# A change to a kernel

A Trainium2 kernel in Tile. Each change is traced through the code before it is run; then its result is given, and at the end why.

## The inputs

From the reference program:

~~~python
D_MODEL = 1024
BATCH = 1
SEQ = 1024
DEPTH = 2
CHUNK = 64
D_MIX = D_MODEL
D_RET = D_MIX // 2
D_SB = D_MIX - D_RET
RET_HEADS = 4
RET_HEAD_DIM = D_RET // RET_HEADS
SB_HEADS = 8
SB_HEAD_DIM = D_SB // SB_HEADS
Q_BLOCK = 128
ROPE_BASE = 10000.0
EPS = 1e-6
ADA_SCALE = 0.2
SPLIT_SIZES = [D_RET] * 4 + [D_SB] * 4
D_IN = sum(SPLIT_SIZES)
kernel_name = "hybrid_retention_stickbreaking_block"
_drawn_inputs = setup_inputs
def setup_inputs(seed: int = 0) -> dict:
    key = jax.random.key(seed)
    ks = jax.random.split(key, 8)
    f32 = jnp.float32
    x = jax.random.normal(ks[0], (BATCH, SEQ, D_MODEL), f32)
    c = jax.random.normal(ks[1], (BATCH, D_MODEL), f32)
    norm_g = 1.0 + 0.02 * jax.random.normal(ks[2], (DEPTH, D_MODEL), f32)
    w_ada = jax.random.normal(ks[3], (DEPTH, D_MODEL, 3 * D_MODEL), f32) * (ADA_SCALE * D_MODEL ** -0.5)
    b_ada = 0.02 * jax.random.normal(ks[4], (DEPTH, 3 * D_MODEL), f32)
    w_in = jax.random.normal(ks[5], (DEPTH, D_MODEL, D_IN), f32) * (D_MODEL ** -0.5)
    w_out = jax.random.normal(ks[6], (DEPTH, D_MIX, D_MODEL), f32) * (D_MIX ** -0.5)
    final_g = 1.0 + 0.02 * jax.random.normal(ks[7], (D_MODEL,), f32)
    return {"x": x, "c": c, "norm_g": norm_g, "w_ada": w_ada, "b_ada": b_ada,
            "w_in": w_in, "w_out": w_out, "final_g": final_g}
def setup_inputs(seed=0):
    import zlib
    import numpy as np
    out = dict(_drawn_inputs(seed))
    spreads = {}
    factors = {'norm_g': 8.0, 'b_ada': 3.616, 'final_g': 2.861}
    for name, (base, spread) in spreads.items():
        noise = np.random.default_rng([zlib.crc32(name.encode()), seed]).standard_normal(out[name].shape)
        drawn = base * np.exp(spread * noise) if base else spread * noise
        out[name] = __import__('jax').numpy.asarray(drawn.astype(out[name].dtype))
    for name, factor in factors.items():
        out[name] = (out[name] * factor).astype(out[name].dtype)
    return out
~~~

## The kernel

This version passes the check below. Parts that the changes do not touch are left out, as marked.

~~~python
import math
from contextlib import ExitStack
import numpy as np
import concourse.bass as bass
import concourse.tile as tile
from concourse import mybir
from concourse._compat import with_exitstack
from concourse.masks import make_identity
F16 = mybir.dt.float16
BF16 = mybir.dt.bfloat16
F32 = mybir.dt.float32
AF = mybir.ActivationFunctionType
ALU = mybir.AluOpType
PSUM = bass.MemoryType.PSUM
DRAM = bass.MemoryType.DRAM
P = 128
S = 1024
D = 1024
DEPTH = 2
NK = D // P
NT = S // P
CH = 512
EPS = 1e-6
WS = 256.0
DS = 1.0 / WS
AS = 256.0
VS = 16.0
RS = 2.0 ** -10
# ... lines 29 to 33 left out
    same = (i[:, None] // 64) == (i[None, :] // 64)
# ... lines 35 to 44 left out
def rotary_constants():
    f = np.float32
    inv = (f(10000.0) ** (-np.arange(64, dtype=f) / f(64))).astype(f)
    ang = (np.arange(S, dtype=f)[:, None] * inv[None, :]).astype(f)
    cs = np.stack([np.cos(ang.astype(np.float64)), np.sin(ang.astype(np.float64))]) * DS
    return np.ascontiguousarray(
        cs.astype(f).reshape(2, NT, P, 64).transpose(2, 1, 0, 3)
    )
MASK, COLS, BDEC = retention_constants()
class Engine:
    def __init__(self, flow, kind, real):
        self.flow, self.kind, self.real = flow, kind, real
    def __getattr__(self, name):
        real = getattr(self.real, name)
        def run(*args, **kw):
            real(*args, **kw)
            outs = [kw.get("out", args[0] if args else None)]
            ins = [a for a in (*args[0 if "out" in kw else 1:], *(v for k, v in kw.items() if k != "out"))
                   if isinstance(a, bass.AP)]
            outs += [kw["accum_out"]] if "accum_out" in kw else []
            self.flow.note(self.kind, name, outs, ins)
        return run
class Flow:
    def __init__(self):
        self.clock = dict(pe=0.0, act=0.0, dve=0.0, pool=0.0, sp=0.0, dma=0.0)
        self.streams = []
        self.done = {}
        self.ready = {}
        self.used = {}
# ... lines 74 to 81 left out
    def ring(self, tile, tag, bufs):
        r = self.rings.setdefault(tag, [])
        if len(r) >= bufs:
            self.used[tile.tensor.name] = self.last.get(r[-bufs], 0.0)
        r.append(tile.tensor.name)
        return tile
    def price(self, kind, name, outs, ins):
        n = outs[0].free_size()
        if kind == "pe":
# ... lines 91 to 94 left out
            rows, cols = ins[0].shape[0], outs[0].shape[0]
            turn = 97 * (self.shape not in (None, (rows, cols)))
            self.shape = rows, cols
            if 64 in (rows, cols):
# ... lines 99 to 126 left out
    def issue(self, name, outs, ins):
        if name == "dma_start_transpose":
            return 1290
        if outs[0].space == DRAM:
            return 365
        return 480 if ins[0].space == DRAM else 600
    def part(self, a):
        name = a.tensor.name
        return (name, a.offset // self.grain.get(name, 1)) if name in self.big else name
    def note(self, kind, name, outs, ins):
# ... lines 137 to 150 left out
        for a in (*ins, *outs):
            if a.space == PSUM:
                self.bank.setdefault(a.tensor.name, {})[kind] = e
            self.last[a.tensor.name] = max(self.last.get(a.tensor.name, 0.0), e)
            if a.tensor.name not in self.big:
                self.used[a.tensor.name] = max(self.used.get(a.tensor.name, 0.0), e)
        e += dict(pe=220, act=180, dve=220, pool=150, dma=960)[kind]
        for a in outs:
            self.ready[self.part(a)] = max(self.ready.get(self.part(a), 0.0), e)
        self.end = e
    def mark(self, key):
        self.done[key] = self.end
    def spawn(self, rank, gen, needs=(), room=None, eng=None, slack=0):
        self.n += 1
        self.streams.append([rank, self.n, gen, needs, room, eng, slack, self.clock["pe"]])
    def lift(self, gen, rank):
        for s in self.streams:
            if s[2] is gen:
                s[0] = rank
    def at(self, s):
        rank, n, gen, needs, room, eng, slack, t = s
        if room is not None and not room():
            return None
        for k in needs:
            if isinstance(k, bass.AP):
                if self.part(k) not in self.ready:
                    return None
                t = max(t, self.ready[self.part(k)] + slack)
            elif k in self.done:
                t = max(t, self.done[k] + slack)
            else:
                return None
        if eng == "pe":
            t += SLACK
        elif eng is not None:
            t = max(t, self.clock[eng] - 300)
        return t
    def run(self):
        while self.streams:
            can = [(t, s) for t, s in ((self.at(s), s) for s in self.streams) if t is not None]
            if not can:
                raise RuntimeError("no stream can go on: " + "; ".join(
                    f"{s[2].__name__} {[k for k in s[3] if isinstance(k, tuple)]}" for s in self.streams))
# ... lines 194 to 206 left out
class Slots:
    def __init__(self, flow, pool, bufs):
        self.flow, self.pool, self.bufs = flow, pool, bufs
    def tile(self, shape, dtype, tag, name, bufs=None):
        bufs = bufs or self.bufs
        return self.flow.ring(self.pool.tile(shape, dtype, tag=tag, bufs=bufs, name=name), tag, bufs)
class Room:
    def __init__(self, n):
        self.n = n
    def has(self, n=1):
        return lambda: self.n >= n
DRAIN, NORM, FEED, ADAPT, ATTEND, SPARE, MAIN, WARM = range(8)
LATER = 400
LOADED = 400
SLACK = 400
@with_exitstack
def trunk(ctx: ExitStack, tc, x, c, norm_g, w_ada, b_ada, w_in, w_out, final_g,
          rot, rmask, rcols, out):
    nc = tc.nc
    flow = Flow()
    pe, act, dve, pool, sp = (Engine(flow, k, e) for k, e in (
        ("pe", nc.tensor), ("act", nc.scalar), ("dve", nc.vector), ("pool", nc.gpsimd), ("dma", nc.sync)))
    const = ctx.enter_context(tc.tile_pool(name="const", bufs=1))
    big = Slots(flow, ctx.enter_context(tc.tile_pool(name="big", bufs=1)), 1)
    wk = Slots(flow, ctx.enter_context(tc.tile_pool(name="wk", bufs=2)), 2)
    ps = Slots(flow, ctx.enter_context(tc.tile_pool(name="ps", bufs=2, space=PSUM)), 2)
    dram = ctx.enter_context(tc.tile_pool(name="dram", bufs=1, space=DRAM))
# ... lines 234 to 239 left out
    def f4(name):
        return wk.tile([P, 1024], F32, tag="f4", bufs=N4, name=name)
    def f2(name, tag="f2", bufs=4):
        return wk.tile([P, 512], F32, tag=tag, bufs=bufs, name=name)
    def bank(name, tag="g", bufs=5):
        return ps.tile([P, 512], F32, tag=tag, bufs=bufs, name=name)
    def take(n=1):
        yield (), roomg.has(n)
        roomg.n -= n
    def apart(tile):
        flow.big.add(tile.tensor.name)
        return tile
    ident = const.tile([P, P], F32, name="ident")
    make_identity(nc, ident)
    own = const.tile([P, S], BF16, name="own")
    pool.memset(own[:, :S - P], 0.0)
    dve.tensor_copy(own[:, S - P:], ident)
    ones = const.tile([P, P], F32, name="ones")
    pool.memset(ones, 1.0)
    nhalf = const.tile([P, 1], F32, name="nhalf")
# ... lines 260 to 262 left out
    x1 = dram.tile([NT, P, D], F32, name="x1")
    x2 = dram.tile([NT, P, D], F32, name="x2")
    def first_tile(t):
        xt = f4("xt")
        sp.dma_start(out=xt, in_=x_v[t])
        return xt
    first_x = [first_tile(t) for t in range(4)]
    room4.n -= 4
    c_sb = const.tile([P, NK], F32, name="c_sb")
    sp.dma_start(out=c_sb, in_=c.rearrange("o (p k) -> (o p) k", k=NK))
    rows = wk.tile([64, P], F32, tag="f2", bufs=4, name="rows")
    sp.dma_start(out=rows[0:48], in_=b_ada.rearrange("l (r q) -> (l r) q", q=P))
    sp.dma_start(out=rows[48:64], in_=norm_g.rearrange("l (r q) -> (l r) q", q=P))
    rcols_sb = const.tile([P, 8], F32, name="rcols_sb")
    sp.dma_start(out=rcols_sb, in_=rcols)
    c_act = const.tile([P, NK], F32, name="c_act")
    act.activation(c_act, c_sb, AF.Sigmoid)
    dve.tensor_mul(c_act, c_act, c_sb)
    bg = const.tile([P, 64], F32, name="bg")
# ... lines 282 to 287 left out
    shs = [const.tile([P, NK], F32, name=f"sh{l}") for l in range(DEPTH)]
    s1s = [const.tile([P, NK], F32, name=f"s1{l}") for l in range(DEPTH)]
    gates = {}
    def staged(srcs, use, ahead=2):
        sts = []
        for k in range(len(srcs)):
            while len(sts) < min(k + ahead + 1, len(srcs)):
                if len(sts) > k and not roomst.n:
                    break
                yield (), roomst.has()
                roomst.n -= 1
                st = f2("wst", "wst", 4)
                src = srcs[len(sts)]
                dst = st if len(src.shape) == 2 else st.rearrange("p (s q) -> p s q", s=4)
                sp.dma_start(out=dst, in_=src)
                sts.append(st)
            yield [sts[k]], None, "dve", LOADED
            yield from use(k, sts[k])
            flow.mark(("read", sts[k].tensor.name))
            freed(sts[k])
    def ada_half(l, third, hf):
        yield (), roomt.has()
        roomt.n -= 1
        acc = f2("acc")
        src = w_ada[l].rearrange("(p k) f -> p k f", k=NK)
        f0 = third * D + hf * 512
        def use(k, st):
            if k == 0:
                dve.tensor_scalar(acc, st, c_act[:, 0:1], None, op0=ALU.mult)
            else:
                dve.scalar_tensor_tensor(out=acc, in0=st, scalar=c_act[:, k:k + 1], in1=acc,
                                         op0=ALU.mult, op1=ALU.add)
            yield ()
        yield from staged([src[:, k, f0:f0 + 512] for k in range(NK)], use, 1)
        yield [acc]
        return acc
    def modulation(l):
        for third, m in ((1, s1s[l]), (0, shs[l])):
            for hf in range(2):
                acc = yield from ada_half(l, third, hf)
                yield from take()
                pt = bank("pm")
                for k in range(4):
                    pe.matmul(pt[:, k:k + 1], acc[:, k * P:(k + 1) * P], ones[:, 0:1],
                              start=True, stop=True)
                roomt.n += 1
                c0 = l * 24 + third * 8 + hf * 4
                yield [pt]
                dve.tensor_add(m[:, hf * 4:hf * 4 + 4], pt[:, :4], bg[:, c0:c0 + 4])
                roomg.n += 1
            if third == 1:
                dve.tensor_mul(m, m, bg[:, 48 + l * 8:48 + l * 8 + 8])
        flow.mark(("mod", l))
    def gate_rows(l):
        gate = wk.tile([P, D], F32, tag="gate", bufs=1, name="gate")
        sp.dma_start(out=gate, in_=b_ada[l:l + 1, 2 * D:3 * D].broadcast_to([P, D]))
        for hf in range(2):
            acc = yield from ada_half(l, 2, hf)
            yield from take()
            pt = bank("pg")
            pe.matmul(pt, ones, acc, start=True, stop=True)
            roomt.n += 1
            gs = gate[:, hf * 512:(hf + 1) * 512]
            yield [pt]
            dve.tensor_add(gs, pt, gs)
            roomg.n += 1
        gates[l] = gate
        flow.mark(("gate", l))
    sums = apart(bank("sums", "av", 1))
    def summed(pt, ks, third):
        m = (shs, s1s)[third][0]
        kk = slice(ks[0], ks[-1] + 1)
        dve.tensor_add(m[:, kk], pt[:, 0:len(ks)], bg[:, third * 8:third * 8 + 8][:, kk])
        if third:
            dve.tensor_mul(m[:, kk], m[:, kk], bg[:, 48:56][:, kk])
        for k in ks:
            flow.mark(("first", third, k))
    def first_columns(acc, ks, third):
        pt = sums[:, 8 * third + ks[0]:8 * third + ks[-1] + 1]
        yield ()
        for i in range(len(ks)):
            pe.matmul(pt[:, i:i + 1], acc[:, i * P:(i + 1) * P], ones[:, 0:1], start=True, stop=True)
        yield [pt]
        summed(pt, ks, third)
    def first_direct(ks, st, third):
        pt = sums[:, 8 * third + ks[0]:8 * third + ks[-1] + 1]
        yield ()
        for i in range(len(ks)):
            for r in range(NK):
                pe.matmul(pt[:, i:i + 1], st[:, r, i * P:(i + 1) * P], c_act[:, r:r + 1],
                          start=(r == 0), stop=(r == NK - 1))
        yield [pt]
        summed(pt, ks, third)
    def first_scale(ks, scale):
        yield (), roomt.has()
        roomt.n -= 1
        two = f2("acc").rearrange("p (a f) -> p a f", a=2)[:, :, 0:len(ks) * P]
        for r in range(NK):
            yield [scale], None, "dve"
            acc = two[:, r % 2]
            if r < 2:
                dve.tensor_scalar(acc, scale[:, r], c_act[:, r:r + 1], None, op0=ALU.mult)
            else:
                dve.scalar_tensor_tensor(out=acc, in0=scale[:, r], scalar=c_act[:, r:r + 1], in1=acc,
                                         op0=ALU.mult, op1=ALU.add)
        acc = two[:, 0]
        dve.tensor_add(acc, acc, two[:, 1])
        yield [acc]
        yield from first_columns(acc, ks, 1)
        roomt.n += 1
    def first_shift(ks, shift):
        def products():
            for r in range(NK):
                yield (), None, "act"
                act.mul(shift[:, r], shift[:, r], c_act[:, r:r + 1])
                flow.mark(("product", ks[0], r))
        flow.spawn(FEED, products(), [shift])
        for r in range(1, NK):
            yield [shift[:, 0], shift[:, r], ("product", ks[0], r)], None, "pool"
            pool.tensor_tensor(out=shift[:, 0], in0=shift[:, 0], in1=shift[:, r], op=ALU.add)
        yield [shift]
        yield from first_columns(shift[:, 0], ks, 0)
    def adapt(l):
        yield from gate_rows(l)
        if l + 1 < DEPTH:
            yield from modulation(l + 1)
    def rstd_of(xt):
        yield (), roomt.has(), "act"
        roomt.n -= 1
        junk = wk.tile([P, D], BF16, tag="f2", bufs=4, name="junk")
        ss = wk.tile([P, 1], F32, tag="ss", bufs=4, name="ss")
        act.activation(junk, xt, AF.Square, accum_out=ss)
        roomt.n += 1
        yield [ss]
        ms = wk.tile([P, 1], F32, tag="ms", bufs=4, name="ms")
        pool.tensor_scalar(ms, ss, 1.0 / D, EPS, op0=ALU.mult, op1=ALU.add)
        r = wk.tile([P, 1], F32, tag="rs", bufs=4, name="rs")
        pool.tensor_tensor(out=r, in0=ms, in1=nhalf[:, 0:1], op=ALU.pow)
        yield [r]
        return r
    def normalised(xt):
        r = yield from rstd_of(xt)
        act.mul(xt, xt, r[:, 0:1])
    H = {}
    def h_chunk(l, ch, xns, i, n):
        if ch == 0 and i == 0:
            H[l] = (apart(big.tile([P, NK, S], F16, tag="hh", name="hh")),
                    apart(big.tile([P, NK, S], F16, tag="hl", name="hl")))
        hh, hl = H[l]
        for k in range(i, NK, n):
            yield [*xns, ("mod", l)], roomt.has(), "dve"
            roomt.n -= 1
            yield from take()
            pt = bank("pht")
            for j in range(4):
                pe.transpose(pt[:, j * P:(j + 1) * P], xns[j][:, k * P:(k + 1) * P], ident)
            h32 = f2("h32")
            yield [pt]
            dve.tensor_scalar(h32, pt, s1s[l][:, k:k + 1], shs[l][:, k:k + 1],
                              op0=ALU.mult, op1=ALU.add)
            sl = slice(ch * CH, (ch + 1) * CH)
            roomg.n += 1
            flow.spawn(DRAIN, h_parts(l, ch, k, sl, h32), [h32])
        if not ch:
            room4.n += 4 / n
        else:
            room4.n += 2 / n
            roomq.n += 1 / n
    def turned(ch, xns, xT):
        for k in range(NK):
            yield xns, roomg.has()
            roomg.n -= 1
            pt = bank("xt")
            for j in range(4):
                pe.transpose(pt[:, j * P:(j + 1) * P], xns[j][:, k * P:(k + 1) * P], ident)
            flow.spawn(DRAIN, kept(ch, k, pt, xT), [pt])
        if not ch:
            room4.n += 4
        else:
            room4.n += 2
            roomq.n += 1
    def kept(ch, k, pt, xT):
        ts = slice(ch * CH, (ch + 1) * CH)
        if k % 2:
            act.copy(xT[:, k, ts], pt)
        else:
            dve.tensor_copy(xT[:, k, ts], pt)
        roomg.n += 1
        yield [xT[:, k, ts], ("first", 0, k), ("first", 1, k)], roomt.has()
        roomt.n -= 1
        hh, hl = H[0]
        scale, shift = s1s[0][:, k:k + 1], shs[0][:, k:k + 1]
        h32 = f2("h32")
        pool.tensor_scalar(h32, xT[:, k, ts], scale, shift, op0=ALU.mult, op1=ALU.add)
        act.activation(hh[:, k, ts], xT[:, k, ts], AF.Identity, scale=scale, bias=shift)
        yield [h32, hh[:, k, ts]]
        dve.tensor_sub(hl[:, k, ts], h32, hh[:, k, ts])
        flow.mark(("h", 0, ch, k))
        roomt.n += 1
    def h_parts(l, ch, k, sl, h32):
        hh, hl = H[l]
        act.copy(hh[:, k, sl], h32)
        yield [hh[:, k, sl]]
        dve.tensor_sub(hl[:, k, sl], h32, hh[:, k, sl])
        flow.mark(("h", l, ch, k))
        roomt.n += 1
    W = {}
    def weight(g):
        w = apart(wk.tile([P, 2, 512], F16, tag="w", bufs=NW, name="w"))
        W.setdefault(g, []).append(w)
    def split(g, k, st):
        w = W[g][k]
        act.mul(w[:, 0], st, WS)
        yield [w[:, 0]], None, "dve", LATER
        dve.scalar_tensor_tensor(out=w[:, 1], in0=st, scalar=WS, in1=w[:, 0],
                                 op0=ALU.mult, op1=ALU.subtract)
        flow.mark(("w", g, k))
        flow.mark(("read", st.tensor.name))
        freed(st)
    def freed(st):
        flow.spawn(DRAIN, again(), [("read", st.tensor.name)])
    def again():
        roomst.n += 1
        yield ()
    def feed():
        for g, pieces in groups[1:]:
            for k in range(NK):
                yield (), lambda: roomw.n and roomst.n
                roomw.n -= 1
                roomst.n -= 1
                weight(g)
                st = f2("wst", "wst", 4)
                src = pieces(k)
                sp.dma_start(out=st if len(src.shape) == 2 else st.rearrange("p (s q) -> p s q", s=4), in_=src)
                flow.spawn(FEED, split(g, k, st), [st], None, "dve", LOADED)
    def in_pieces(l, first, off):
        src = w_in[l].rearrange("(k p) (s q) -> k p s q", p=P, s=8)
        return lambda k: src[k][:, first:first + 4, off:off + P]
    def out_pieces(l, hf):
        src = w_out[l].rearrange("(k p) f -> k p f", p=P)
        return lambda k: src[k][:, hf * 512:(hf + 1) * 512]
    groups = []
    for l in range(DEPTH):
        for i in range(4):
            groups.append((("P", l, i), in_pieces(l, 4, i * P)))
            groups.append((("R", l, i), in_pieces(l, 0, i * P)))
        for hf in range(2):
            groups.append((("O", l, hf), out_pieces(l, hf)))
    def three(acc, ah, al, bh, bl, keys, last=False):
        for k in range(NK):
            yield keys(k), None, "pe"
            pe.matmul(acc, ah(k), bh(k), start=(k == 0), stop=False)
            pe.matmul(acc, ah(k), bl(k), start=False, stop=False)
            pe.matmul(acc, al(k), bh(k), start=False, stop=(k == NK - 1))
            roomw.n += last
    Y = {}
    def y_of(l):
        if l not in Y:
            Y[l] = apart(big.tile([P, NK, NT, 2, P], F16, tag="y", name="y"))
        return Y[l]
    Q = {}
    def stick_project(l, p):
        hh, hl = H[l]
        g = ("P", l, p)
        yield [("w", g, 0)], lambda: roomq.n >= 1 and roomv.n
        roomq.n -= 1
        roomv.n -= 1
        w = W[g]
        qk = [apart(wk.tile([P, 2, S], F16, tag="qk", bufs=4, name=name)) for name in "qk"]
        vt = [apart(wk.tile([P, 2, 4, P], F16, tag="vt", bufs=4, name=f"vt{j}")) for j in range(2)]
        sgs = [None, None]
        Q[l, p] = qk, vt, sgs
        def project(col, ch, last=False):
            acc = bank("acc", "pj", 2)
            cs = slice(col * P, (col + 1) * P)
            ts = slice(ch * CH, (ch + 1) * CH)
            yield from three(acc, lambda k: w[k][:, 0, cs], lambda k: w[k][:, 1, cs],
                             lambda k: hh[:, k, ts], lambda k: hl[:, k, ts],
                             lambda k: [("w", g, k), ("h", l, ch, k)], last)
            return acc
        def queries(col, ch, acc, mine):
            t, ts = qk[col], slice(ch * CH, (ch + 1) * CH)
            act.mul(t[:, 0, ts], acc, DS)
            yield [t[:, 0, ts]]
            dve.scalar_tensor_tensor(out=t[:, 1, ts], in0=acc, scalar=DS, in1=t[:, 0, ts],
                                     op0=ALU.mult, op1=ALU.subtract)
            roomg.n += mine
            flow.mark(("qk"[col], l, p, ch))
        def values(ch, acc, mine):
            yield (), roomfl.has()
            roomfl.n -= 1
            fl = wk.tile([P, 2, CH], F16, tag="fl", bufs=1, name="fl")
            act.mul(fl[:, 0], acc, DS)
            yield [fl]
            dve.scalar_tensor_tensor(out=fl[:, 1], in0=acc, scalar=DS, in1=fl[:, 0],
                                     op0=ALU.mult, op1=ALU.subtract)
            roomg.n += mine
            yield [fl]
            sp.dma_start_transpose(out=vt[ch].rearrange("p a j e -> p (a j) e"),
                                   in_=fl.rearrange("p a t -> p (a t)"))
            flow.mark(("v", l, p, ch))
            yield [("v", l, p, ch)]
            roomfl.n += 1
        def gates_of(ch, acc, mine):
            yield (), roomt.has()
            roomt.n -= 1
            sig = f2("sig")
            act.activation(sig, acc, AF.Sigmoid, scale=DS)
            sg = y_of(l)[:, 4 + p, 4 * ch:4 * ch + 4].rearrange("p t a q -> p (t a q)").bitcast(F32)
            yield [sig]
            dve.scalar_tensor_tensor(out=sg, in0=acc, scalar=DS, in1=sig, op0=ALU.mult, op1=ALU.mult)
            roomg.n += mine
            sgs[ch] = sg
            roomt.n += 1
            flow.mark(("sg", l, p, ch))
        def drain(col, ch, acc, mine=0):
            f = (lambda: queries(col, ch, acc, mine), lambda: queries(col, ch, acc, mine),
                 lambda: values(ch, acc, mine), lambda: gates_of(ch, acc, mine))[col]
            flow.spawn(DRAIN, f(), [acc])
        def begin(ch, cols, accs, mine):
            for k in range(NK):
                for col, acc in zip(cols, accs):
                    yield [("w", g, k), ("h", l, ch, k)], None, "pe"
                    cs, ts = slice(col * P, (col + 1) * P), slice(ch * CH, (ch + 1) * CH)
                    pe.matmul(acc, w[k][:, 0, cs], hh[:, k, ts], start=(k == 0), stop=False)
                    pe.matmul(acc, w[k][:, 0, cs], hl[:, k, ts], start=False, stop=False)
                    pe.matmul(acc, w[k][:, 1, cs], hh[:, k, ts], start=False, stop=(k == NK - 1))
            for col, acc, m in zip(cols, accs, mine):
                drain(col, ch, acc, m)
            flow.mark(("begun", l, ch))
        def later():
            yield [("h", 0, 1, 0)]
            yield from take(3)
            yield from begin(1, range(3), [bank("acc") for i in range(3)], (1, 1, 1))
        first = []
        if p == 0:
            yield from take(2)
            accs = [bank("acc", "pj", 2) for i in range(2)] + [bank("acc") for i in range(2)]
            if l == 0:
                first = [(col, 0) for col in range(4)] + [(col, 1) for col in range(3)]
                flow.spawn(MAIN, later())
                yield from begin(0, range(4), accs, (0, 0, 1, 1))
                yield [("begun", 0, 1)]
            else:
                first = [(col, 0) for col in range(4)]
                yield from begin(0, range(4), accs, (0, 0, 1, 1))
            flow.spawn(ATTEND, attend(l, p))
        for ch in range(2):
            for col in range(3):
                if (col, ch) not in first:
                    acc = yield from project(col, ch)
                    drain(col, ch, acc)
            if p and ch == 0:
                flow.spawn(ATTEND, attend(l, p))
        for ch in range(2):
            if (3, ch) not in first:
                acc = yield from project(3, ch, ch == 1)
                drain(3, ch, acc)
    def attend(l, p):
        yield (), rooma.has()
        rooma.n -= 1
        at = {}
        for b in range(NT):
            need = [(o, l, p, i) for i in range(b // 4 + 1) for o in "qk"]
            home = None
            if p == 3 and b in (5, 6):
                yield [*need, ("through", l)]
                home = apart(big.tile([P, 4, 1024], F32, tag=("hh", "hl")[b - 5], name="home"))
                flow.grain[home.tensor.name] = 1024
            else:
                yield need, room4.has(2 if b < 4 else 4)
                room4.n -= 2 if b < 4 else 4
            flow.spawn(ATTEND, head_pair(l, p, b, at, home))
            if b == 0:
                flow.spawn(ATTEND, weigh(l, p, at))
        flow.mark(("taken", l, p))
        rooma.n += 1
    def head_pair(l, p, b, at, home):
        q, k = Q[l, p][0]
        n = (b + 1) * P
        if b < 4:
            betas, keeps = [], []
            for j in range(2):
                both = f4("both")
                betas.append(both[:, 0:512])
                keeps.append(both[:, 512:])
        elif home is not None:
            betas, keeps = [home[:, j] for j in range(2)], [home[:, 2 + j] for j in range(2)]
        else:
# ... lines 677 to 699 left out
    def head_block(l, p, b, j, at, beta, keep, home):
# ... lines 701 to 720 left out
        if b % 2 == 0 and (b >= 4 or j == 0):
            yield [keep, *order], roomat.has()
            roomat.n -= 1
            ta = apart(wk.tile([P, 16, 2, P], F16, tag="at", bufs=NA, name="ta"))
# ... lines 725 to 729 left out
        for ss in ([slice(0, b + 1)] if b < NT - 1 else [slice(0, 4), slice(4, 8)]):
            sp.dma_start_transpose(out=at[b // 2, j][:, 2 * ss.start:2 * ss.stop, b % 2],
                                   in_=flat[:, ss].rearrange("p s a q -> p (s a q)"))
        flow.mark(("at", l, p, b, j))
        yield [("at", l, p, b, j)]
        room4.n += home is None
    def before(l, p):
        return (l, p - 1) if p else (l - 1, 3)
    def weigh(l, p, at):
        yield [("ys", *before(l, p), 1)] if l + p else []
        vt, sgs = Q[l, p][1:]
        for i in range(NT // 2):
# ... lines 742 to 757 left out
            if b % 4 == 3:
# ... lines 759 to 773 left out
                roomt.n += 1
                flow.mark(("ys", l, p, ch))
    def retention_project(l, h):
        hh, hl = H[l]
# ... lines 778 to 781 left out
        mask = wk.tile([P, P], F32, tag="rmask", name="mask")
        sp.dma_start(out=mask, in_=rmask[:, h])
        for b in range(NT):
# ... lines 785 to 787 left out
            turn = wk.tile([P, 2, 64], F32, tag="rot", bufs=2, name="turn")
# ... lines 789 to 794 left out
            roomr.n -= 1
            flow.spawn(DRAIN, retain(l, h, b, acc, state, turn, mask), [acc, turn])
    def retain(l, h, b, acc, state, turn, mask):
        y = y_of(l)
        ts = slice(b * P, (b + 1) * P)
        qk = acc[:, 0:256].rearrange("p (a f) -> p a f", a=4)
        gs = wk.tile([P, P], F32, tag="rg", bufs=3, name="rg")
        act.activation(gs, acc[:, 384:512], AF.Sigmoid, scale=DS)
        kdec = rcols_sb[:, h:h + 1]
        vd = wk.tile([P, 2, P], F16, tag="rvd", bufs=3, name="vd")
        act.mul(vd[:, 0], acc[:, 256:384], kdec)
        t1 = wk.tile([P, 4, 64], F32, tag="rt1", bufs=3, name="t1")
        t2 = wk.tile([P, 4, 64], F32, tag="rt2", bufs=3, name="t2")
# ... lines 808 to 817 left out
        pool.tensor_tensor(out=t1[:, 1::2], in0=t1[:, 1::2], in1=t2[:, 0::2], op=ALU.add)
        turned = t1.rearrange("p a f -> p (a f)")
        rk = t2.rearrange("p a f -> p (a f)").bitcast(F16).rearrange("p (a f) -> p a f", a=2)
        yield [t1]
        act.copy(rk[:, 0], turned)
        yield [rk]
        pool.tensor_tensor(out=rk[:, 1], in0=turned, in1=rk[:, 0], op=ALU.subtract)
        yield [rk]
        qkT = wk.tile([P, 4, P], F16, tag="rqkT", bufs=3, name="rqkT")
        sp.dma_start_transpose(out=qkT, in_=rk.rearrange("p a f -> p (a f)"))
        flow.mark(("qkT", l, h, b))
        def product(o, ah, al, bh, bl, start=True, stop=True):
            pe.matmul(o, ah, bh, start=start, stop=False)
            pe.matmul(o, ah, bl, start=False, stop=False)
            pe.matmul(o, al, bh, start=False, stop=stop)
        old, old16 = state[0] or (None, None)
        if b < NT - 1:
# ... lines 835 to 838 left out
            new = wk.tile([P, P], F32, tag="rst", bufs=3, name="rst")
# ... lines 840 to 846 left out
            new16 = wk.tile([P, 2, P], F16, tag="rs16", bufs=3, name="rs16")
# ... lines 848 to 856 left out
        product(psc[:, 0:P], qkT[:, 1], qkT[:, 3], qkT[:, 0], qkT[:, 2])
        sm = turned[:, 0:P]
        sm16 = turned[:, P:].bitcast(F16).rearrange("p (a f) -> p a f", a=2)
        yield [psc]
        dve.tensor_mul(sm, psc[:, 0:P], mask)
# ... lines 862 to 873 left out
        st = wk.tile([P, 6], F32, tag="rbs", name="rbs")
        dve.bn_stats(out=st, in_=po[:, 0:P])
        mv = wk.tile([P, 2], F32, tag="rmv", name="rmv")
        dve.bn_aggr(out=mv, in_=st)
        ve = wk.tile([P, 1], F32, tag="rve", name="rve")
        pool.tensor_tensor(out=ve, in0=mv[:, 1:2], in1=rcols_sb[:, 4 + h:5 + h], op=ALU.add)
        rs = wk.tile([P, 1], F32, tag="rrs", name="rrs")
# ... lines 881 to 885 left out
        if b % 2 == 0:
            yield (), roomy.has()
            roomy.n -= 1
            state[1][b // 2] = apart(wk.tile([P, 2, 2, P], F16, tag="ry", bufs=2, name="yt"))
            flow.mark(("ry", l, h, b + 1))
        yield [rs, y0, *([("ry", l, h, b)] if b % 2 else [])]
        both = state[1][b // 2]
# ... lines 893 to 895 left out
        dve.scalar_tensor_tensor(out=yt[:, 1], in0=y0, scalar=rs[:, 0:1], in1=yt[:, 0],
                                 op0=ALU.mult, op1=ALU.subtract)
        flow.mark(("yt", l, h, b))
        roomr.n += 1
        if b % 2:
# ... lines 901 to 903 left out
            for i in (b - 1, b):
                flow.mark(("yr", l, h, i))
            yield [("yr", l, h, b)]
            roomy.n += 1
    def out_project(l, xres, xnew):
# ... lines 909 to 912 left out
        for t0, hf in ((0, 0), (0, 1), (4, 0), (4, 1)):
# ... lines 914 to 917 left out
            for t in range(t0, t0 + 4):
# ... lines 919 to 933 left out
                yield from three(acc, lambda k: y[:, k, t, 0], lambda k: y[:, k, t, 1],
                                 lambda k: w[k][:, 0], lambda k: w[k][:, 1],
                                 lambda k: [("w", g, k), ("gate", l),
                                            ("yr", l, k, t) if k < 4 else ("ys", l, k - 4, t // 4)], t == NT - 1)
                flow.spawn(DRAIN, residual(l, hf, t, acc, xs, xt if whole else None, xnew), [acc, xs])
    final = []
    def final_row():
        room4.n -= 1
        final.append(f4("fg"))
        sp.dma_start(out=final[0], in_=final_g.rearrange("(o d) -> o d", o=1).broadcast_to([P, D]))
        flow.mark("final")
        yield ()
    def whole_tile(l, t):
        last = l == DEPTH - 1
        if t < 6 or last:
            yield [("taken", l, 3), *(["final"] if last else [])], room4.has()
            room4.n -= 1
            return f4("xt")
        yield (), roomq.has(0.5)
        roomq.n -= 0.5
        return wk.tile([P, D], F32, tag="qk", bufs=4, name="xt")
    def residual(l, hf, t, acc, xs, xt, xnew):
        fs = slice(hf * 512, (hf + 1) * 512)
        yield (), roomt.has()
        up = f2("up")
        dve.scalar_tensor_tensor(out=up, in0=acc, scalar=1.0 / WS, in1=gates[l][:, fs],
                                 op0=ALU.mult, op1=ALU.mult)
        dve.tensor_add(xs, xs, up)
        yield [xs], None, None, LATER if xt is None else 0
        if xt is None or l + 1 < DEPTH:
            sp.dma_start(out=xnew[t][:, fs], in_=xs)
            flow.mark(("x", l, t, hf))
        if xt is None:
            roomt.n += 1
        if xt is not None:
            flow.spawn(NORM, finish(l, t, xt), [xt])
        elif hf:
            flow.spawn(NORM, again_whole(l, t, xnew), [("x", l, t, i) for i in range(2)])
    def again_whole(l, t, xnew):
        xt = yield from whole_tile(l, t)
        sp.dma_start(out=xt, in_=xnew[t])
        yield [xt]
        yield from finish(l, t, xt)
    def final_tile(g, xt):
        l, y, w, fg = DEPTH - 1, y_of(DEPTH - 1), W[g], final[0]
        t = NT - 1
        sq = apart(wk.tile([P, 4], F32, tag="sq", bufs=1, name="sq"))
        half = slice(0, 512)
        def squares(cols, i):
            junk = wk.tile([P, 512], BF16, tag="f2", bufs=4, name="junk")
            act.activation(junk[:, cols], xt[:, cols if i == 0 else slice(cols.start + 512, cols.stop + 512)],
                           AF.Square, scale=D ** -0.5, accum_out=sq[:, i:i + 1])
        def known():
            yield (), roomt.has()
            squares(half, 0)
            yield [sq[:, 0:1]]
            pool.tensor_tensor(out=xt[:, half], in0=xt[:, half], in1=fg[:, half], op=ALU.mult)
        def part(i, acc):
            cols = slice(256 * i, 256 * i + 256)
            fs = slice(512 + 256 * i, 768 + 256 * i)
            yield (), roomt.has()
            up = f2("up")
            dve.scalar_tensor_tensor(out=up[:, cols], in0=acc[:, 0:256], scalar=1.0 / WS, in1=gates[l][:, fs],
                                     op0=ALU.mult, op1=ALU.mult)
            dve.tensor_add(xt[:, fs], xt[:, fs], up[:, cols])
            yield [xt]
            squares(cols, 1 + i)
            yield [sq[:, 1 + i:2 + i]]
            if i == 0:
                pool.tensor_scalar(sq[:, 3:4], sq[:, 0:1], 1.0, EPS, op0=ALU.mult, op1=ALU.add)
                pool.tensor_tensor(out=sq[:, 3:4], in0=sq[:, 3:4], in1=sq[:, 1:2], op=ALU.add)
                pool.tensor_tensor(out=xt[:, fs], in0=xt[:, fs], in1=fg[:, fs], op=ALU.mult)
                return
            pool.tensor_tensor(out=sq[:, 3:4], in0=sq[:, 3:4], in1=sq[:, 2:3], op=ALU.add)
            r = wk.tile([P, 1], F32, tag="rs", bufs=4, name="r")
            pool.tensor_tensor(out=r, in0=sq[:, 3:4], in1=nhalf[:, 0:1], op=ALU.pow)
            yield [r]
            act.mul(xt[:, half], xt[:, half], r[:, 0:1])
            sp.dma_start(out=out_v[NT - 1][:, half], in_=xt[:, half])
            dve.scalar_tensor_tensor(out=xt[:, fs], in0=xt[:, fs], scalar=r[:, 0:1], in1=fg[:, fs],
                                     op0=ALU.mult, op1=ALU.mult)
            dve.tensor_scalar(xt[:, 512:768], xt[:, 512:768], r[:, 0:1], None, op0=ALU.mult)
            sp.dma_start(out=out_v[NT - 1][:, 512:], in_=xt[:, 512:])
        flow.spawn(DRAIN, known(), [xt])
        for i in range(2):
            cs = slice(256 * i, 256 * i + 256)
            acc = bank("acc", "pj", 2)
            yield from three(acc[:, 0:256], lambda k: y[:, k, t, 0], lambda k: y[:, k, t, 1],
                             lambda k: w[k][:, 0, cs], lambda k: w[k][:, 1, cs],
                             lambda k: [("w", g, k), ("gate", l)])
            flow.spawn(DRAIN, part(i, acc), [acc, xt])
    xns = {}
    def finish(l, t, xt):
        if l + 1 < DEPTH:
            yield from normalised(xt)
            xns[t] = xt
            if t % 4 == 3:
                n = 2 if t == 3 else 2
                for i in range(n):
                    flow.spawn(NORM, h_chunk(l + 1, t // 4, [xns[t - 3 + j] for j in range(4)], i, n),
                               [("at", l, 3, b, j) for b in (5, 6) for j in range(2)])
        else:
            r = yield from rstd_of(xt)
            dve.scalar_tensor_tensor(out=xt, in0=xt, scalar=r[:, 0:1], in1=final[0],
                                     op0=ALU.mult, op1=ALU.mult)
            yield [xt]
            room4.n += 1
            sp.dma_start(out=out_v[t], in_=xt)
    def layers():
        xres = x_v
        for l in range(DEPTH):
            last = l == DEPTH - 1
            yield [("h", l, 0, 0)]
            for i in range(4):
                yield from stick_project(l, i)
                if i == 0:
                    rest = adapt(l)
                    flow.spawn(SPARE, rest)
                if i == 1:
                    flow.lift(rest, ADAPT)
                yield from retention_project(l, i)
            flow.mark(("through", l))
            xnew = (x1, x2)[l]
            yield from out_project(l, xres, xnew)
            xres = xnew
    def first_norm(t, xt, xT):
        if t % 2 == 0:
            st = wk.tile([P, 2, 6], F32, tag="xbs", bufs=4, name="st")
            for j in range(2):
                dve.bn_stats(out=st[:, j], in_=xt[:, j * 512:(j + 1) * 512])
            mv = wk.tile([P, 2], F32, tag="xmv", bufs=4, name="mv")
            dve.bn_aggr(out=mv, in_=st)
            yield [mv]
            ms = wk.tile([P, 1], F32, tag="ms", bufs=4, name="ms")
            pool.tensor_scalar(ms, mv[:, 0:1], mv[:, 0:1], mv[:, 1:2], op0=ALU.mult, op1=ALU.add)
            pool.tensor_scalar(ms, ms, 1.0, EPS, op0=ALU.mult, op1=ALU.add)
            r = wk.tile([P, 1], F32, tag="rs", bufs=4, name="rs")
            pool.tensor_tensor(out=r, in0=ms, in1=nhalf[:, 0:1], op=ALU.pow)
            yield [r]
            act.mul(xt, xt, r[:, 0:1])
        else:
            yield from normalised(xt)
        xns[t] = xt
        four = range(t // 4 * 4, t // 4 * 4 + 4)
        if all(i in xns for i in four):
            flow.spawn(NORM, turned(t // 4, [xns[i] for i in four], xT))
    def start():
        def load_x(t):
            if t < 4:
                xt = first_x[t]
            elif t > 5:
                room4.n -= 1
                xt = first_tile(t)
            else:
                roomq.n -= 0.5
                xt = wk.tile([P, D], F32, tag="qk", bufs=4, name="xt")
                sp.dma_start(out=xt, in_=x_v[t])
            flow.spawn(NORM, first_norm(t, xt, xT), [xt])
        xT = apart(big.tile([P, NK, S], F32, tag="y", name="xT"))
        H[0] = (apart(big.tile([P, NK, S], F16, tag="hh", name="hh")),
                apart(big.tile([P, NK, S], F16, tag="hl", name="hl")))
        for t in range(4):
            load_x(t)
        src = w_ada[0].rearrange("(p k) f -> p k f", k=NK)
        g, pieces = groups[0]
        roomat.n -= 2
        pairs = []
        def home(k, i):
            if k in (0, 3, 4, 7):
                return f4("ada").rearrange("p (r q) -> p r q", r=NK)
            if not i:
                pairs.append(wk.tile([P, 2, NK, P], F32, tag="at", bufs=NA, name="ada"))
            return pairs[-1][:, i]
        def over(k):
            room4.n += 2
            yield ()
        for k in range(NK):
            if k == 2:
                for t in range(4, NT):
                    if t == 6:
                        yield (), room4.has(2)
                    load_x(t)
            if k in (0, 3, 4, 7):
                yield (), room4.has(2)
                room4.n -= 2
                flow.spawn(DRAIN, over(k), [("first", i, k) for i in range(2)])
            if k in (5, 6):
                yield [("first", i, k - 4) for i in range(2)]
            for i, third in enumerate((1, 0)):
                st = home(k, i)
                if k not in (0, 3, 4, 7):
                    apart(st)
                f0 = third * D + k * P
                sp.dma_start(out=st, in_=src[:, :, f0:f0 + P])
                f = first_direct([k], st, third) if k < 4 else (first_shift, first_scale)[third]([k], st)
                flow.spawn(FEED, f, [st])
            yield (), roomst.has()
            roomst.n -= 1
            roomw.n -= 1
            weight(g)
            st = f2("wst", "wst", 4)
            sp.dma_start(out=st.rearrange("p (s q) -> p s q", s=4), in_=pieces(k))
            flow.spawn(FEED, split(g, k, st), [st])
        yield [("first", i, n) for i in range(2) for n in range(NK)]
        roomat.n += 2
        flow.spawn(FEED, feed(), [("first", 0, NK - 1), ("first", 1, NK - 1)])
    def awake():
        idle = bank("idle", "pj", 2)
        while ("h", 0, 0, 0) not in flow.done:
            yield [own]
            pe.matmul(idle[:, 0:256], own[:, 0:P], own[:, 0:256], start=True, stop=True)
    flow.spawn(NORM, start())
    flow.spawn(WARM, awake())
    flow.spawn(MAIN, layers())
    flow.run()
_INS = ["x", "c", "norm_g", "w_ada", "b_ada", "w_in", "w_out", "final_g"]
def kernel(**inputs):
    import concourse.bacc as bacc
    from concourse.bass_utils import run_bass_kernel_spmd
    nc = bacc.Bacc("TRN2", target_bir_lowering=False, num_devices=1)
    arrays, args = {}, []
    consts = {"rot": rotary_constants(), "rmask": MASK, "rcols": COLS}
    for name in [*_INS, *consts]:
        a = np.ascontiguousarray(inputs[name] if name in inputs else consts[name])
        arrays[f"in_{name}_dram"] = a
        args.append(nc.dram_tensor(f"in_{name}_dram", a.shape, mybir.dt.from_np(a.dtype),
                                   kind="ExternalInput").ap())
    args.append(nc.dram_tensor("out_0_dram", (1, S, D), F32, kind="ExternalOutput").ap())
    with tile.TileContext(nc) as tc:
        trunk(tc, *args)
    r = run_bass_kernel_spmd(nc, [arrays], core_ids=[0])
    return r.results[0]["out_0_dram"]
~~~

## The check

Each version is built for the chip and then run in the instruction-level simulator with its race detector on. The run must end, and the outputs must be finite and agree with the reference within bounds. A version can fail by a data race, a semaphore race, a deadlock, NaN or inf, wrong values, a read of memory that it has not written, or a refusal by the build. The simulator fills memory that was never written with NaN and refuses most reads of bytes that still belong to an earlier tile. Tile gives a tile its slot at its first write; tiles of one tag take their slots in the order in which the code first writes them, while other ready work may be reordered; a deadlock over slots is found when the kernel is built.

## Change 1, to the kernel above

~~~diff
--- before.py
+++ after.py
@@ -461,6 +461,7 @@
             for j in range(4):
                 pe.transpose(pt[:, j * P:(j + 1) * P], xns[j][:, k * P:(k + 1) * P], ident)
             flow.spawn(DRAIN, kept(ch, k, pt, xT), [pt])
+        flow.mark(("turned", ch))
         if not ch:
             room4.n += 4
         else:
@@ -498,7 +499,7 @@
     def split(g, k, st):
         w = W[g][k]
         act.mul(w[:, 0], st, WS)
-        yield [w[:, 0]], None, "dve", LATER
+        yield [w[:, 0]], None, *((None, 0) if g == groups[0][0] else ("dve", LATER))
         dve.scalar_tensor_tensor(out=w[:, 1], in0=st, scalar=WS, in1=w[:, 0],
                                  op0=ALU.mult, op1=ALU.subtract)
         flow.mark(("w", g, k))
@@ -1113,10 +1114,12 @@
                     if t == 6:
                         yield (), room4.has(2)
                     load_x(t)
+            if k == 7:
+                yield [("turned", 1)]
             if k in (0, 3, 4, 7):
                 yield (), room4.has(2)
                 room4.n -= 2
-                flow.spawn(DRAIN, over(k), [("first", i, k) for i in range(2)])
+                flow.spawn(DRAIN, over(k), [*[("first", i, k) for i in range(2)], *([] if k else [("turned", 0)])])
             if k in (5, 6):
                 yield [("first", i, k - 4) for i in range(2)]
             for i, third in enumerate((1, 0)):
@@ -1139,8 +1142,10 @@
         flow.spawn(FEED, feed(), [("first", 0, NK - 1), ("first", 1, NK - 1)])
     def awake():
         idle = bank("idle", "pj", 2)
-        while ("h", 0, 0, 0) not in flow.done:
+        while True:
             yield [own]
+            if ("h", 0, 0, 0) in flow.done:
+                return
             pe.matmul(idle[:, 0:256], own[:, 0:P], own[:, 0:256], start=True, stop=True)
     flow.spawn(NORM, start())
     flow.spawn(WARM, awake())
~~~

### Trace

1. Hunks in order.
 - `turned` gains `flow.mark(("turned", ch))` after its transposes and before the `room4` return. It is bookkeeping only.
 - `split` yields `(None, 0)` instead of `("dve", LATER)` for group `groups[0][0]`. This moves the issue time of the `w[:, 1]` write from `wst` and `w[:, 0]`.
 - `start` waits for `("turned", 1)` before k = 7, and `over(0)` also needs `("turned", 0)`. Both concern tag `f4` and `room4`.
 - `awake` tests the `h` mark after the yield. It touches PSUM tag `pj`.

2. Is the `split` yield well formed? `*((None, 0) if ... else ("dve", LATER))` has its conditional inside the parentheses. The yielded tuple is (needs, room, eng, slack), four items as before. `at` handles `eng` None by skipping both branches, and slack 0 only adds nothing; `residual` yields the same form. `groups` is filled before `flow.run()`, so `groups[0][0]` is `("P", 0, 0)` when any split runs, and `g` in `start` is that same tuple. The syntax and the names hold.

3. Does the earlier subtract lose an order? It still needs `w[:, 0]`, written by `act.mul(w[:, 0], st, WS)`, and `st` came in by a DMA waited on with `[st]`. `mark(("w", g, k))` and `freed(st)` still follow the subtract in code. The cross-engine read of `w[:, 0]` by VectorE is a tracked dependence, so Tile emits its semaphore. Operands are unchanged: SBUF f32 and f16, all 128 partitions from start 0. Only the place in the DVE stream moves, and every input producer is already emitted by then.

4. Can `("turned", 1)` be waited on for ever? First trips: k = 0 and 1 load ada columns. At k = 2, `load_x` runs for t = 4..7, with a `room4.has(2)` before t = 6. So all of tiles 4..7 have `first_norm` spawned before k = 7. `first_norm` spawns `turned(1, ...)` once `xns` holds 4..7. `turned` needs only `xns` and `roomg`.

5. `roomg` comes back in `kept`, at `roomg.n += 1`, right after the copy to `xT` and before the yield on `("first", 0, k)`. So `turned(1)` needs no `("first", i, 7)`, which would have closed a cycle with k = 7. `normalised` for odd t needs `roomt`. Holders of `roomt` there are `first_scale` for k = 4, 5, 6 and `kept` after its yield; each returns it without needing k = 7. `kept` takes `roomt` only once its first marks exist. No cycle found.

6. Does `over(0)` with `("turned", 0)` starve the k = 2 wait? `turned(0)` needs xns 0..3, loaded before the loop, and `roomg`. It returns four `room4` without an intervening yield after its mark. The k = 2 wait can therefore be met by `turned(0)` itself. The value of N4 is in the left-out lines.

7. How do `f4` slots rotate? Write order is xt0..3, ada0 twice, xt6, xt7, ada3 twice, ada4 twice, ada7 twice. Suppose N4 were 6 and the slots were passed on in write order: xt6, xt7 take xt0 and xt1's places, ada3 takes xt2, xt3's, ada4 takes ada0's, ada7 takes xt6, xt7's. Readers of these are `turned(0)`, `turned(0)`, ada0's matmuls, and `turned(1)`. The added waits put each release in code before its successor's write. With 8, in the same write order, ada3 and ada4 take xt0..3's places and ada7 takes ada0's, also already released. Totals are kept: each k in (0, 3, 4, 7) takes 2 and `over` returns 2.

8. `awake`: the first trip yields `[own]`, then tests, then multiplies. Middle trips are as before. Last trip: once `h` 0,0,0 is marked, the resumption returns with no matmul. `idle` shares `pj` (bufs 2) with the two accumulators that `stick_project` allocates after `("h", 0, 0, 0)`; the second needs `idle`'s bank. Previously a yield straddling the mark could write `idle` later; now every `idle` write is emitted before the mark. `idle` is never read, so a missing write cannot expose stale data. Each surviving matmul has `start=True, stop=True` in its own bank.

9. New marks: `("turned", ch)` is spelled alike at writer and readers. `self.end` is already set by the preceding transposes.

10. Weighing: the riskiest new point is the k = 7 wait, a possible stuck stream; it is closed by `kept` returning `roomg` before its wait on the first marks. N4, other room sizes and `run` are left out. No data operand changes. The forecast is that this version passes.

Verdict before the run: it passes the check (chance of passing: 93 in 100).

### Result

The version passed the check. It also gave the right result on a Trainium2 chip.

## Why change 1 passed

A near version deadlocked:

~~~text
DeadlockException: Deadlock detected!
Tile acc_350 (needed by I-364, InstMatmult from kernel.py::60) is waiting for a slot of tag 'pj' of pool 'ps' (bufs=2); all of that tag's slots are held by acc_349, idle_154.
Tile ada_427 (needed by I-428, InstDMACopy from kernel.py::60) is waiting for a slot of tag 'at' of pool 'wk' (bufs=2); all of that tag's slots are held by ada_282, ada_391.
If the tiles on a line above must be live at the same time, raise bufs= for their tag or give some of them another tag.
  line 1165, in kernel: with tile.TileContext(nc) as tc:
~~~

From that version to this one:

~~~diff
--- before.py
+++ after.py
@@ -1143,6 +1143,8 @@
     def awake():
         idle = bank("idle", "pj", 2)
-        while ("h", 0, 0, 0) not in flow.done:
+        while True:
             yield [own]
+            if ("h", 0, 0, 0) in flow.done:
+                return
             pe.matmul(idle[:, 0:256], own[:, 0:P], own[:, 0:256], start=True, stop=True)
     flow.spawn(NORM, start())
~~~

The place that could most easily have broken is the handover of tag `pj`, which has two slots. `awake` holds one through `idle`, and `stick_project` takes two more tiles with `bank("acc", "pj", 2)` after `("h", 0, 0, 0)` is marked.

In the near version the mark was tested before `yield [own]`. A trip could pass the test, be suspended, and emit its matmul into `idle` after the mark, behind the code that writes the second accumulator. That accumulator needs the slot of `idle`, and `idle` cannot be released before its own later matmul on the same engine. The message shows this: acc_350 waits at I-364 while acc_349 and idle_154 hold both slots. The line on ada_427 and tag `at` is likely a consequence, since readers of the held ada tiles stand behind the blocked matmul.

Here `if ("h", 0, 0, 0) in flow.done: return` stands between the yield and the matmul, so each `idle` write is emitted before the mark and so before either accumulator. The rule, from the code and the message, is that, where an engine issues in the written order, a tile's last access on that engine must be emitted before the write on it that needs its slot.

The kernel before the change has the old loop and passed. Likely its schedule put no late trip there; `run` is partly left out.

The trace in hindsight. The forecast was right. Step 8 decided it: it saw that the second accumulator "needs `idle`'s bank" and that "a yield straddling the mark could write `idle` later", which is the near version's deadlock. Step 10 ranked the k = 7 wait as riskiest; the near run shows that the `pj` handover, already closed in step 8, was the one to name. Step 7 rested on guessed values 6 and 8 for N4, whose definition is left out, and on slots passed on in write order; in that order its slot rotations recount correctly for both. The pass settles that the k = 7 wait is met and that no slot cycle remains in this build. The second fault that could be feared, the late `idle` write, is absent from this version.

To carry over. When a generator loop tests a stop flag and then yields before it writes a tile, check whether the write can be emitted after the tile's successors of the same tag; if it can, a test between the resumption and the write prevents it.
